# A change to a kernel

A Trainium2 kernel in Tile. Each change is traced through the code before it is run; then its result is given, and at the end why.

## The inputs

From the reference program:

~~~python
D_MODEL = 1024
BATCH = 1
SEQ = 2048
DEPTH = 1
DEC_BATCH = 8
DEC_SEQ = 16
PAST_LEN = 512
CHUNK = 64
Q_BLOCK = 128
EPS = 1e-6
D_SSD = 512
SSD_HEAD_DIM = 64
N_SSD_HEADS = D_SSD // SSD_HEAD_DIM
N_SSD_GROUPS = 2
SSD_HEADS_PER_GROUP = N_SSD_HEADS // N_SSD_GROUPS
D_STATE = 128
SSD_CONV_W = 4
SSD_CONV_DIM = D_SSD + 2 * N_SSD_GROUPS * D_STATE
D_FOX = 512
FOX_HEAD_DIM = 64
N_FOX_HEADS = D_FOX // FOX_HEAD_DIM
FOX_SCALE = FOX_HEAD_DIM ** -0.5
D_MIX = D_SSD + D_FOX
IN_COLS = D_SSD + SSD_CONV_DIM + N_SSD_HEADS + 3 * D_FOX + N_FOX_HEADS
D_FF = 2816
FFN_CONV_W = 3
kernel_name = 'hymba_ssd_fox_convffn_stream_step'
_drawn_inputs = setup_inputs
def setup_inputs(seed: int = 0) -> dict:
    key = jax.random.key(seed)
    ks = jax.random.split(key, 24)
    f32 = jnp.float32
    nrm = lambda k, shape, s=1.0: jax.random.normal(k, shape, f32) * s
    dt0 = jnp.exp(jax.random.uniform(ks[12], (DEPTH, N_SSD_HEADS), f32) * (math.log(0.1) - math.log(0.001)) + math.log(0.001))
    return {
        'x_prompt': nrm(ks[0], (BATCH, SEQ, D_MODEL)),
        'x_sample': nrm(ks[1], (DEC_BATCH, DEC_SEQ, D_MODEL)),
        'cache_fox_k': nrm(ks[2], (DEPTH, DEC_BATCH, PAST_LEN, N_FOX_HEADS, FOX_HEAD_DIM)),
        'cache_fox_v': nrm(ks[3], (DEPTH, DEC_BATCH, PAST_LEN, N_FOX_HEADS, FOX_HEAD_DIM)),
        'cache_fox_logf': jax.nn.log_sigmoid(nrm(ks[4], (DEPTH, DEC_BATCH, PAST_LEN, N_FOX_HEADS)) + 3.0),
        'state_ssd': nrm(ks[5], (DEPTH, DEC_BATCH, N_SSD_HEADS, SSD_HEAD_DIM, D_STATE), 0.5),
        'state_ssd_conv': nrm(ks[6], (DEPTH, DEC_BATCH, SSD_CONV_W - 1, SSD_CONV_DIM)),
        'state_ffn_conv': nrm(ks[7], (DEPTH, DEC_BATCH, FFN_CONV_W - 1, 2 * D_FF)),
        'norm1_g': 1.0 + nrm(ks[8], (DEPTH, D_MODEL), 0.02),
        'w_in': nrm(ks[9], (DEPTH, D_MODEL, IN_COLS), D_MODEL ** -0.5),
        'ssd_conv_w': nrm(ks[10], (DEPTH, SSD_CONV_W, SSD_CONV_DIM), SSD_CONV_W ** -0.5),
        'ssd_conv_b': nrm(ks[11], (DEPTH, SSD_CONV_DIM), 0.02),
        'ssd_dt_bias': dt0 + jnp.log(-jnp.expm1(-dt0)),
        'ssd_a_log': jnp.log(jax.random.uniform(ks[13], (DEPTH, N_SSD_HEADS), f32, 1.0, 16.0)),
        'ssd_d': 1.0 + nrm(ks[14], (DEPTH, N_SSD_HEADS), 0.1),
        'ssd_norm_g': 1.0 + nrm(ks[15], (DEPTH, D_SSD), 0.02),
        'fox_f_bias': jax.random.uniform(ks[16], (DEPTH, N_FOX_HEADS), f32, 1.0, 5.0),
        'w_out': nrm(ks[17], (DEPTH, D_MIX, D_MODEL), D_MIX ** -0.5),
        'norm2_g': 1.0 + nrm(ks[18], (DEPTH, D_MODEL), 0.02),
        'w_up': nrm(ks[19], (DEPTH, D_MODEL, 2 * D_FF), D_MODEL ** -0.5),
        'ffn_conv_w': nrm(ks[20], (DEPTH, FFN_CONV_W, 2 * D_FF), FFN_CONV_W ** -0.5),
        'ffn_conv_b': nrm(ks[21], (DEPTH, 2 * D_FF), 0.02),
        'w_down': nrm(ks[22], (DEPTH, D_FF, D_MODEL), D_FF ** -0.5),
        'final_norm_g': 1.0 + nrm(ks[23], (D_MODEL,), 0.02),
    }
def setup_inputs(seed=0):
    import zlib
    import numpy as np
    out = dict(_drawn_inputs(seed))
    spreads = {}
    factors = {'cache_fox_logf': 8.203,
     'ssd_norm_g': 3.718,
     'norm2_g': 2.874,
     'ffn_conv_b': 4.457,
     'final_norm_g': 8.437}
    for name, (base, spread) in spreads.items():
        noise = np.random.default_rng([zlib.crc32(name.encode()), seed]).standard_normal(out[name].shape)
        drawn = base * np.exp(spread * noise) if base else spread * noise
        out[name] = __import__('jax').numpy.asarray(drawn.astype(out[name].dtype))
    for name, factor in factors.items():
        out[name] = (out[name] * factor).astype(out[name].dtype)
    return out
~~~

## The kernel

This version passes the check below. Parts that the changes do not touch are left out, as marked.

~~~python
from contextlib import ExitStack
import concourse.bass as bass
import concourse.tile as tile
from concourse import mybir
from concourse.masks import make_identity
from concourse._compat import with_exitstack
F32 = mybir.dt.float32
F32R = mybir.dt.float32r
BF16 = mybir.dt.bfloat16
AF = mybir.ActivationFunctionType
ALU = mybir.AluOpType
AX = mybir.AxisListType
PSUM = bass.MemoryType.PSUM
DRAM = bass.MemoryType.DRAM
P = 128
D = 1024
KT = D // P
SEQ = 2048
NB = 8
# ... lines 20 to 22 left out
NTILE = TOK // P
SMP = NTILE - 1
# ... lines 25 to 27 left out
NFF = FF // P
# ... lines 29 to 31 left out
PAD1 = 4
PAD2 = 2
NPART = 4
# ... lines 35 to 40 left out
KB = 4
DQ = "sass"
YB = 9
WB = 6
XB = 1
QB = 4
PB = 5
WA = 3
# ... lines 49 to 54 left out
def hybrid_step(ctx: ExitStack, tc: tile.TileContext, i: dict, o: dict):
    nc = tc.nc
    V, S, G, T = nc.vector, nc.scalar, nc.gpsimd, nc.tensor
    dma, dW, dS, dA = ({"s": nc.sync, "a": nc.scalar, "g": nc.gpsimd}[x].dma_start for x in DQ)
    ctx.enter_context(nc.allow_non_contiguous_dma(reason="small layout moves"))
    dram = ctx.enter_context(tc.tile_pool(name="dram", bufs=1, space=DRAM))
# ... lines 61 to 67 left out
    mix_d = dram.tile([NTILE, P, KT, P], F32, name="mix_d")
# ... lines 69 to 72 left out
    const = ctx.enter_context(tc.tile_pool(name="const", bufs=1))
    ident = const.tile([P, P], F32, name="ident")
# ... lines 75 to 78 left out
    cb = B.enter_context(tc.tile_pool(name="cb", bufs=1, side="right"))
    ones = cb.tile([P, P], F32, name="ones")
    V.memset(ones, 1.0)
    g1c = cb.tile([P, KT], F32, name="g1c")
    nc.scalar.dma_start(g1c, i["g1c"])
    def split(src, hi, lo, heng, leng):
        if heng is S:
            S.copy(hi, src)
        else:
            heng.tensor_copy(hi, src)
        leng.tensor_sub(lo, src, hi.bitcast(F32))
    def split2(src, hi, lo, leng):
        S.copy(hi, src)
        m = src.shape[1] // 2
        for c in (slice(0, m), slice(m, 2 * m)):
            leng.tensor_sub(lo[:, c], src[:, c], hi[:, c].bitcast(F32))
    def rsq(ss, n):
        G.tensor_scalar(ss, ss, 1.0 / n, EPS, op0=ALU.mult, op1=ALU.add)
        G.tensor_tensor(ss, ss, mhalf[:, 0:ss.shape[1]], op=ALU.pow)
# ... lines 98 to 108 left out
    psb = B.enter_context(tc.tile_pool(name="psb", bufs=1, space=PSUM, side="right"))
    ap_ = A.enter_context(tc.tile_pool(name="a", bufs=1, reuse_waits="tile"))
    psa = A.enter_context(tc.tile_pool(name="psa", bufs=1, space=PSUM, reuse_waits="tile"))
    def at(shape, tag, bufs, dt=F32):
        return ap_.tile(shape, dt, tag=tag, name=tag, bufs=bufs)
# ... lines 114 to 117 left out
    def bt_(shape, tag, bufs, dt=F32):
        return bp.tile(shape, dt, tag=tag, name=tag, bufs=bufs)
# ... lines 120 to 125 left out
    def a_head(p):
        first = p == 0
        prev = wins_of[p - 1][-1] if p else None
        wins_of[p] = []
        todo = []
        for e, w in enumerate(part_windows(p)):
            todo.append((e, w, w[0] // P, 2, PAD1, i["xTw"][w[0] // 256]))
            if w[2]:
                todo.append((e, w, SMP, 1, PAD1 + w[1] - w[0], i["xTs"]))
        def load(e, w, c0, n, col, xsrc):
            xTs = []
            for kk in range(0, KT, 4):
                xT = at([P, 4, 256], "qk" if first and e and n == 2 else "xT", 2)
                dma(xT[:, :, :n * P], xsrc[:, kk:kk + 4])
                xTs.append(xT)
            return xTs
        def sizes_by_columns(n, xTs):
            sq = at([P, 2, 4, 256], "cmw", WA)
            for kk in range(2):
                S.activation(sq[:, kk, :, :n * P], xTs[kk][:, :, :n * P], AF.Square)
            pz = tpt()
            for c in range(n):
                for k in range(KT):
                    T.matmul(pz[:, c:c + 1], sq[:, k // 4, k % 4, c * P:(c + 1) * P], ones[:, 0:1], start=k == 0, stop=k == KT - 1)
            ss = at([P, 2], "ss", 4)
# ... lines 151 to 170 stand in the diff
            N = n * P
            if col == PAD1:
                W = win_width(w, PAD1)
                wt = at([P, 2, KT, W], f"nT{e}", 1, F32R)
                if not e and first:
                    V.memset(wt[:, :, :, 0:PAD1].bitcast(F32), 0.0)
                else:
                    pw, pt = wins_of[p][0] if e else prev
                    ed = PAD1 + pw[1] - pw[0]
                    V.tensor_copy(wt[:, :, :, 0:PAD1], pt[:, :, :, ed - PAD1:ed].bitcast(F32))
                wins_of[p].append((w, wt))
            wt = wins_of[p][e][1]
            pr = tpt()
            for c in range(n):
                T.matmul(pr[:, c * P:(c + 1) * P], ones, dgs[c], start=True, stop=True)
            for kk in range(0, KT, 4):
                xT = xTs[kk // 4]
                for k in range(4):
# ... lines 189 to 209 stand in the diff
        xTs = load(*todo[1])
        dgs = diagonals(ss[2:4])
        yield
        yield from rows(*todo[1], xTs, dgs)
        yield
    def gates(p, dtf):
        n = 5 if p == 0 else 4
        cs = [SMP] if p == 0 else []
        t = at([P, 5, 16], "g_t", 1)
        u = at([P, 5, 16], "g_u", 1)
        s = at([P, 5, 16], "g_s", 1)
        z = at([P, 5, 16], "g_z", 1)
        ac = at([P, 5, 16], "g_a", 1)
        t, u, s, z, ac = (x[:, :n] for x in (t, u, s, z, ac))
        V.tensor_add(t, dtf[:, :n], b16[:, None, :].to_broadcast([P, n, 16]))
# ... lines 225 to 230 stand in the diff
        V.tensor_mul(z, s, s)
# ... lines 232 to 237 stand in the diff
        ld = at([P, 5, 16], "g_ld", 1)[:, :n]
        V.tensor_mul(ld[:, :, 0:8], t[:, :, 0:8], abc[:, None, :].to_broadcast([P, n, 8]))
        V.tensor_scalar_mul(ld[:, :, 8:16], t[:, :, 8:16], -1.0)
        lf = at([P, 5, 8], "g_lf", 1)[:, :n]
        V.tensor_copy(lf, ld[:, :, 8:16])
# ... lines 243 to 248 stand in the diff
        T.matmul(pc[:, 128:192], ones, ld[:, 0:4].rearrange("p c x -> p (c x)"), start=True, stop=True)
        if p == 0:
            T.matmul(pc[:, 64:80], btri, ld[:, 4], start=True, stop=True)
            T.matmul(pc[:, 192:208], blk2, ld[:, 4], start=True, stop=True)
        ct = at([P, 2, 5, 16], "g_ct", 1)[:, :, :n]
        V.tensor_copy(ct, pc[:, 0:256].rearrange("p (a c x) -> p a c x", a=2, x=16)[:, :, :n])
        tp_ = at([P, 5, 8], "g_tp", 1)[:, :n]
        V.tensor_sub(tp_, ct[:, 1, :, 0:8], ct[:, 0, :, 0:8])
        regs = [(slice(0, 4), slice(4 * p, 4 * p + 4))] + ([(slice(4, 5), slice(SMP, SMP + 1))] if p == 0 else [])
        for a, b in regs:
            V.tensor_copy(dt_t[:, b], t[:, a, 0:8])
            V.tensor_copy(acs[:, b], ct[:, 0, a, 0:8])
# ... lines 261 to 266 stand in the diff
        pr = tpt()
        T.transpose(pr[0:8 * n, 0:P], an[:, 0:8 * n], ident)
        ar = at([40, P], "g_ar", 1)
        V.tensor_copy(ar[0:8 * n], pr[0:8 * n, 0:P])
        dS(ac_d[4 * p:4 * p + 4].rearrange("c h p -> (c h) p"), ar[0:32])
        if p == 0:
            dS(ac_d[SMP], ar[32:40])
        nf = at([P, 4, 8], "g_nf", 1)
        for c in range(4):
            V.scalar_tensor_tensor(nf[:, c], ct[:, 0, c, 8:16], -1.0, car, op0=ALU.mult, op1=ALU.subtract)
            V.tensor_add(car, car, ct[:, 1, c, 8:16])
        nh = at([P, 2, 32], "g_nh", 1, F32R)
        split(nf.rearrange("p c h -> p (c h)"), nh[:, 0], nh[:, 1], V, V)
        yield
        for a in range(2):
            pr = tpt()
            for c in range(4):
                T.transpose(pr[0:8, c * P:(c + 1) * P], nh[:, a, c * 8:(c + 1) * 8].bitcast(F32), ident)
# ... lines 285 to 293 left out
        T.matmul(pd[:, 0:64], ones, dm.rearrange("p b h -> p (b h)"), start=True, stop=True)
        S.activation(decs.rearrange("p b h -> p (b h)"), pd[:, 0:64], AF.Exp)
        clf = at([P, 512], "xT", 2)
        dma(clf[:, 0:256], i["clf"])
        pc = tpt()
        T.matmul(pc[:, 0:256], tri, clf[:, 0:256], start=True, stop=True)
        T.matmul(pc[:, 256:512], ones, clf[:, 0:256], start=True, stop=True)
        lcs = pc[:, 0:256].rearrange("p (b c h) -> p b c h", c=4, h=8)
        ltt = pc[:, 256:512].rearrange("p (b c h) -> p b c h", c=4, h=8)
        snf = at([P, 512], "xt", XB)[:, 0:256].rearrange("p (b h c) -> p b h c", h=8, c=4)
# ... lines 304 to 309 left out
        split(snf.rearrange("p b h c -> p (b h c)"), snh[:, 0], snh[:, 1], V, V)
        yield
        pr = tpt()
        for a in range(4):
            T.transpose(pr[:, a * P:(a + 1) * P], snh[:, a // 2, (a % 2) * P:(a % 2 + 1) * P].bitcast(F32), ident)
# ... lines 315 to 321 left out
        V.tensor_reduce(ow, ow8, op=ALU.add, axis=AX.X)
        V.scalar_tensor_tensor(ow, ct[:, 0, 4, 8:16], -1.0, ow, op0=ALU.mult, op1=ALU.subtract)
        owh = at([P, 2, 8], "g_owh", 1, F32R)
        split(ow, owh[:, 0], owh[:, 1], V, V)
        yield
        pr = tpt()
# ... lines 328 to 343 stand in the diff
                    a = PAD1 + (c * P if c != SMP else w[1]) - w[0]
                    for k in range(KT):
                        we = wm[k // 4][:, :, k % 4]
                        T.matmul(ps[:, :n], wt[:, 0, k, a:a + P], we[:, 0, :n], start=k == 0, stop=False)
                        T.matmul(ps[:, :n], wt[:, 0, k, a:a + P], we[:, 1, :n], start=False, stop=False)
                        T.matmul(ps[:, :n], wt[:, 1, k, a:a + P], we[:, 0, :n], start=False, stop=k == KT - 1)
                        if k == KT // 2 - 1:
# ... lines 351 to 356 stand in the diff
                vt = at([P, 256], "ev", 3)
                S.copy(vt, ps[:, 0:256])
                dS(o["v"][c][:, half * 256:(half + 1) * 256], vt)
                if half == 1:
                    V.tensor_copy(dtf[:, 4 if c == SMP else c % 4], ps[:, 256:272])
            return f
        def use_z(half):
            def f(ps, c):
                th = at([P, 256], "ev", 3)
                S.activation(th, ps[:, 0:256], AF.Tanh, scale=0.5)
                zt = at([P, 256], "ev", 3)
# ... lines 368 to 385 stand in the diff
                for k in range(KT):
                    wk = wt[:, :, k, PAD1 - pad:PAD1 - pad + W]
                    T.matmul(ps[:, :W], wc[:, 0, k, :], wk[:, 0], start=k == 0, stop=False)
                    T.matmul(ps[:, :W], wc[:, 0, k, :], wk[:, 1], start=False, stop=False)
                    T.matmul(ps[:, :W], wc[:, 1, k, :], wk[:, 0], start=False, stop=k == KT - 1)
                    if k == KT // 2 - 1:
# ... lines 392 to 397 stand in the diff
            def f(ps, w, W):
                n = w[1] - w[0]
                src = ps[:, 0:n]
                cc = slice(w[0] % 512, w[0] % 512 + n)
                S.activation(sp[:, 0, cc], src, AF.Copy, scale=sc)
                V.scalar_tensor_tensor(sp[:, 1, cc], src, sc, sp[:, 0, cc].bitcast(F32), op0=ALU.mult, op1=ALU.subtract)
                if kind:
                    kf = at([P, 256], "ev", 3)
                    S.copy(kf, src)
                    dS(kT_d[pair, :, w[0]:w[1]], kf)
                if w[2]:
                    st = at([P, 256], "ev", 3)
                    S.activation(st[:, 0:P], ps[:, W - P:W], AF.Copy, scale=sc)
                    dS((o["s_fox_kT"] if kind else qs_d)[pair], st[:, 0:P])
                if w[1] % 512:
                    return
                tt = slice(w[1] - 512, w[1])
                for e in range(2):
                    h = 2 * pair + e
                    hi, lo = (sp[e * 64:(e + 1) * 64, a].bitcast(F32) for a in range(2))
                    dS((k1_d if kind else q1_d)[h, 0, :, tt], hi if kind else lo)
                    dS((k1_d if kind else q1_d)[h, 1, :, tt], lo if kind else hi)
                    dS((k2_d if kind else q2_d)[h, 0:64, tt], hi)
            return f
        def use_x(ct):
            def f(ps, w, W):
                n = w[1] - w[0]
                ac = at([P, 384], "cac", 2)
                th = at([P, 384], "cth", 2)
                off = W - PAD1
                S.activation(ac[:, :off], ps[:, PAD1:W], AF.Identity, scale=cw1[:, ct, 3:4], bias=cw1[:, ct, 4:5])
                for j in range(3):
                    V.scalar_tensor_tensor(ac[:, 0:n], ps[:, 1 + j:1 + j + n], cw1[:, ct, j:j + 1], ac[:, 0:n],
                                           op0=ALU.mult, op1=ALU.add)
                if w[2]:
                    for j in range(3):
                        a = (3 - j) * NB
                        V.scalar_tensor_tensor(ac[:, n + a:off], ps[:, PAD1 + n:W - a], cw1[:, ct, j:j + 1], ac[:, n + a:off],
                                               op0=ALU.mult, op1=ALU.add)
                    V.tensor_add(ac[:, n:n + 24], ac[:, n:n + 24], sc1[:, ct].rearrange("p t b -> p (t b)"))
                S.activation(th[:, :off], ac[:, :off], AF.Tanh)
                V.scalar_tensor_tensor(th[:, :off], th[:, :off], 1.0, ac[:, :off], op0=ALU.add, op1=ALU.mult)
                c0 = w[0] // P
                dS(xb_d[c0:c0 + 2, :, ct, :].rearrange("c p t -> p c t"), th[:, 0:256].rearrange("p (c t) -> p c t", t=P))
                if w[2]:
                    dS(xb_d[SMP, :, ct, :], th[:, 256:384])
                    V.tensor_copy(cs1[:, ct, 3:27], ps[:, W - 24:W])
# ... lines 445 to 459 stand in the diff
    def ssd_chunk(c):
        smp = c == SMP
        xb = bt_([P, 8, P], "xb", 1)
        dma(xb, xb_d[c])
        zt = bt_([P, 512], "zt", 1)
# ... lines 465 to 470 stand in the diff
        pb = pss()
        for g in range(2):
            T.transpose(pb[:, g * P:(g + 1) * P], xb[:, 4 + g], ident)
        for g in range(2):
# ... lines 475 to 478 left out
        S.copy(bt, pb[:, 0:256])
# ... lines 480 to 486 left out
        for k in range(4):
            T.transpose(px[:, k * P:(k + 1) * P], xb[:, k], ident)
# ... lines 489 to 493 left out
        G.tensor_mul(h3(xe), h3(xd), b8(te[:, c]))
        yield
        yield
        py = pss()
        for h in range(8):
            for hf in range(2):
                T.matmul(py[hf * 64:(hf + 1) * 64, h * 64:(h + 1) * 64], sg[:, h, hf * 64:(hf + 1) * 64],
# ... lines 501 to 512 left out
        else:
            for b in range(NB):
                s0 = bt_([P, 512], "k12", KB)
                dma(s0, i["s0T"][b])
# ... lines 517 to 536 left out
        V.scalar_tensor_tensor(yt, yt, 0.5, zt, op0=ALU.mult, op1=ALU.mult)
        yield
        ss = bt_([P, 2], "ss", 2)
# ... lines 540 to 543 left out
        for g in range(2):
            gs = slice(g * 256, (g + 1) * 256)
# ... lines 546 to 554 left out
    def load_k(h, kb):
        k12 = bt_([P, 2, 528], "k12", KB, F32R)
# ... lines 557 to 560 left out
    def load_ks(h, kb):
        ks = bt_([P, 512], "ks", 3, F32R)
# ... lines 563 to 580 left out
    def s_phase(h, qb, done, rest):
# ... lines 582 to 584 left out
        for kb in range(qb + 1):
            ks = load_ks(h, kb)
# ... lines 587 to 614 left out
    late, chores, exps = [], [], []
# ... lines 616 to 620 left out
    def t_phase(h, qb, q12, yl, dn):
# ... lines 622 to 635 left out
        for kb in order:
            kk = load_k(h, kb)
            vr = load_v(h, kb)
            for jj in range(4):
# ... lines 640 to 649 left out
                first = kb == qb and jj == 0
                while len(late) >= (3 if late and late[0][0] == "first" else 2):
                    kind, a, x = late.pop(0)
                    if kind == "first":
                        a.append(psb.tile([P, 512], F32, tag="pv", name="pv", bufs=1))
# ... lines 655 to 657 left out
    def t_rest():
        while late:
            kind, a, x = late.pop(0)
# ... lines 661 to 663 left out
    def attention():
        done, rest = [], []
# ... lines 666 to 673 left out
        for n, (p, h) in enumerate(heads):
# ... lines 675 to 683 left out
            nxt = size[n + 1] if n + 1 < len(heads) else 0
            for _ in t_phase(h, p, done[n], yl, dn):
                k += 1
                if chores:
                    chores.pop(0)()
                while at_s < cum + size[n] + nxt * k // size[n] + LEAD:
                    next(ahead, None)
# ... lines 691 to 693 left out
            while len(done) <= n + 1 < len(heads):
                next(ahead, None)
        t_rest()
    def sample_attention():
        ex = bt_([P, 8, NT], "yt", 1)
        keep = bt_([P, NT], "keep", 1)
        G.affine_select(ex, bh3, pattern=[[-NT, 8], [-1, NT]], compare_op=ALU.is_ge, fill=0.0, base=0, channel_multiplier=1)
# ... lines 701 to 706 left out
        G.affine_select(e3, o3[0:8], pattern=[[-1, 8], [0, NT]], compare_op=ALU.is_equal, fill=0.0, base=0, channel_multiplier=1)
# ... lines 708 to 717 left out
        dma(qTs, qs_d.rearrange("j p t -> p j t"))
        kTs = bt_([P, 4, P], "yt", 1)
        dma(kTs, o["s_fox_kT"].rearrange("j p t -> p j t"))
        qbd = bt_([P, NB, 4, 2 * NT], "q12", QB)
        V.memset(qbd, 0.0)
        for e in range(2):
            rs = slice(e * 64, (e + 1) * 64)
            for j in range(4):
                V.tensor_copy(qbd[rs, :, j, e * NT:(e + 1) * NT], qTs[rs, j].rearrange("p (t b) -> p b t", b=NB))
        for b in range(NB):
            for a in range(2):
                dma(nfb[32 * a:32 * a + 8, 0:PAST].bitcast(F32), sf_d[a, b])
                V.tensor_copy(nfb[32 * a:32 * a + 8, PAST:], nfs[:, a].rearrange("p (t b) -> p b t", b=NB)[:, b])
            kT, vc = [], []
            for a in range(2):
                kt = bt_([P, 2, PAST + NT], "k12", KB)
                dma(kt[:, :, 0:PAST], i["ckT"][b, 2 * a:2 * a + 2].rearrange("j p k -> p j k"))
                V.tensor_copy(kt[:, :, PAST:], kTs.rearrange("p j (t b) -> p j b t", b=NB)[:, 2 * a:2 * a + 2, b])
                kT += [kt[:, 0], kt[:, 1]]
            vn = bt_([NT, 512], "yl", 2)
            dma(vn, o["v"][SMP].rearrange("(t b) d -> b t d", b=NB)[b])
            for a in range(2):
# ... lines 740 to 745 stand in the diff
                for j in range(4):
                    T.matmul(ps[e][32 * j:32 * j + 32, :HW], qbd[:, b, j], kT[j][:, cc], start=True, stop=False,
                             tile_position=(0, 32 * j))
                T.matmul(ps[e][:, :HW], eh, nfb[:, cc], start=False, stop=True)
# ... lines 750 to 756 left out
            for e in range(2):
                S.activation(pr[:, e * HW:(e + 1) * HW], ps[e][:, :HW], AF.Exp, bias=nm[:, 2:3], accum_out=nm[:, 3 + e:4 + e])
# ... lines 759 to 763 left out
            for c in range(4):
                T.transpose(pk[:, c * P:(c + 1) * P], pr[:, c * P:(c + 1) * P], ident)
            pT = bt_([P, 512], "pr", PB)
            S.copy(pT, pk)
            pk = pss()
            T.transpose(pk[0:NT, 0:P], pr[:, PAST:], ident)
# ... lines 770 to 772 left out
            pz = pss()
            for c in range(5):
                for j in range(4):
                    js = slice(j * P, (j + 1) * P)
                    T.matmul(pz[32 * j:32 * j + 32, 0:P], pT[:, c * P + 32 * j:c * P + 32 * j + 32] if c < 4 else pt5[:, 32 * j:32 * j + 32],
                             vc[c][:, js] if c < 4 else vn[:, js], start=c == 0, stop=c == 4, tile_position=(0, 32 * j))
            zs = bt_([P, 64], "zs", 2)
            V.tensor_scalar_mul(zs, pz[:, 0:64], nm[:, 6:7])
            V.scalar_tensor_tensor(zs, pz[:, 64:128], nm[:, 7:8], zs, op0=ALU.mult, op1=ALU.add)
            yield
            pk = pss()
            T.transpose(pk[0:64, 0:P], zs, ident)
            V.tensor_copy(ys.rearrange("p h (t b) -> p h t b", b=NB)[:, :, :, b], pk[0:64, 0:P].rearrange("p (h t) -> p h t", t=NT))
            yield
# ... lines 787 to 793 stand in the diff
            raws[k] = op.tile([P, D], F32, tag="raw", name="raw", bufs=2)
            dma(raws[k], i["w_out"][0, k * P:(k + 1) * P, :])
        load(0)
        load(1)
# ... lines 798 to 815 stand in the diff
        def part(e, k):
            cc = slice(e * 512, (e + 1) * 512)
            T.matmul(ps[e], mx[:, 0, k], wo[k][:, 0, cc], start=k == 0, stop=False)
            T.matmul(ps[e], mx[:, 0, k], wo[k][:, 1, cc], start=False, stop=False)
            T.matmul(ps[e], mx[:, 1, k], wo[k][:, 0, cc], start=False, stop=k == KT - 1)
        with tc.issue_after(after) if after is not None else ExitStack():
            if c >= 12 and c != SMP:
                for k in range(KT):
                    for e in range(2):
                        part(e, k)
            else:
                for e in range(2):
                    for k in range(KT):
# ... lines 829 to 834 stand in the diff
        dS(h_d[c], y)
    ys_ = {}
    nwin = []
    def prep(w, early=False):
        W = win_width(w, PAD2)
        wt = nTp.tile([P, 2, KT, W], F32R, tag="nT", name="nT")
# ... lines 841 to 847 left out
        for c in win_tiles(w):
            col = PAD2 + c * P - w[0] if c != SMP else sb
            nt = tp.tile([P, D], F32, tag="nt", name="nt")
            ss = tp.tile([P, 2], F32, tag="ss", name="ss")
            if early:
                dA(nt, h_d[c])
                for e in range(2):
                    jk = tp.tile([P, 512], F32, tag="ac0", name="ac")
                    S.activation(jk, nt[:, e * 512:(e + 1) * 512], AF.Square, accum_out=ss[:, e:e + 1])
                V.tensor_add(ss[:, 0:1], ss[:, 0:1], ss[:, 1:2])
                src = nt
            else:
                src = yp.tile([P, D], F32, tag="y", name="y")
                dA(src, h_d[c])
                ys_[c] = src
                S.activation(nt, src, AF.Square, accum_out=ss[:, 0:1])
            rsq(ss[:, 0:1], D)
            V.scalar_tensor_tensor(nt, src, ss[:, 0:1], g2B, op0=ALU.mult, op1=ALU.mult)
            for kk in range(2):
                ptt = psm.tile([P, 4, P], F32, tag="mm", name="tp")
                for k in range(4):
                    T.transpose(ptt[:, k, :], nt[:, (4 * kk + k) * P:(4 * kk + k + 1) * P], ident)
                split(ptt, wt[:, 0, 4 * kk:4 * kk + 4, col:col + P], wt[:, 1, 4 * kk:4 * kk + 4, col:col + P], S, V)
        nwin.append((w, wt))
    def load_w(src):
        raw = rp.tile([P, D], F32, tag="raw", name="raw")
        dW(raw, src)
        wr = bp3.tile([P, 2, D], F32R, tag="w", name="wr", bufs=WB)
        split(raw, wr[:, 0], wr[:, 1], S, G)
        return wr
    def up(f, wg, ht, base, w, wt):
# ... lines 879 to 882 left out
        for e in range(2):
            ct = f + e * NFF
            ps = psm.tile([P, 512], F32, tag="mm", name="mm")
            wc = wg[e].rearrange("p a (k c) -> p a k c", c=P)
            mm3(ps, lambda k: wc[:, 0, k, :], lambda k: wc[:, 1, k, :], wt, W, KT)
            ac = tp.tile([P, 512], F32, tag=f"ac{e}", name="ac")
            S.activation(ac[:, :off], ps[:, PAD2:W], AF.Identity, scale=cw2[:, ct, 2:3], bias=cw2[:, ct, 3:4])
            for j in range(2):
                V.scalar_tensor_tensor(ac[:, 0:n], ps[:, j:j + n], cw2[:, ct, j:j + 1], ac[:, 0:n], op0=ALU.mult, op1=ALU.add)
# ... lines 892 to 915 left out
    def finish(c):
        y = ys_.pop(c)
        nt = tp.tile([P, D], F32, tag="nt", name="nt")
        ss = tp.tile([P, 2], F32, tag="ss", name="ss")
        S.activation(nt, y, AF.Square, accum_out=ss[:, 0:1])
# ... lines 921 to 925 left out
    def ffn_part(x):
        part = FPARTS[x]
        tiles = [c for w in part for c in win_tiles(w)]
# ... lines 929 to 969 left out
    G.affine_select(tri, ones, pattern=[[1, P]], compare_op=ALU.is_ge, fill=0.0, base=0, channel_multiplier=-1)
# ... lines 971 to 976 left out
    G.affine_select(btri, blk2, pattern=[[1, P]], compare_op=ALU.is_ge, fill=0.0, base=0, channel_multiplier=-1)
    o3 = ones.rearrange("p (b t) -> p b t", t=NT)
    bh3 = cb.tile([P, 8, NT], F32, name="bh3")
    G.affine_select(bh3, o3, pattern=[[-NT, 8], [0, NT]], compare_op=ALU.is_ge, fill=0.0, base=0, channel_multiplier=1)
    G.affine_select(bh3, bh3, pattern=[[NT, 8], [0, NT]], compare_op=ALU.is_ge, fill=0.0, base=NT - 1, channel_multiplier=-1)
    identb = cb.tile([P, P], BF16, name="identb")
    V.tensor_copy(identb, ident)
    maskT = cb.tile([P, P], BF16, name="maskT")
    V.memset(maskT, 0.0)
    G.affine_select(maskT, maskT, pattern=[[-1, P]], compare_op=ALU.is_ge, fill=NEG, base=0, channel_multiplier=1)
    cw1 = cb.tile([P, 8, 5], F32, name="cw1")
    dma(cw1, i["cw1"])
    V.tensor_scalar_mul(cw1, cw1, 0.5)
    b16 = cb.tile([P, 16], F32, name="b16")
    dma(b16[:, 0:8], i["ssd_dt_bias"][0:1, :].to_broadcast([P, 8]))
    dma(b16[:, 8:16], i["fox_f_bias"][0:1, :].to_broadcast([P, 8]))
    abc = cb.tile([P, 8], F32, name="abc")
    dma(abc, i["ssd_a_log"][0:1, :].to_broadcast([P, 8]))
    S.activation(abc, abc, AF.Exp)
    V.tensor_scalar_mul(abc, abc, -1.0)
    dbc = cb.tile([P, 8], F32, name="dbc")
    dma(dbc, i["ssd_d"][0:1, :].to_broadcast([P, 8]))
    ngB = cb.tile([P, 512], F32, name="ngB")
    dma(ngB, i["ssd_norm_g"][0:1, :].to_broadcast([P, 512]))
# ... lines 1001 to 1013 left out
    s1 = at([P, 512], "xt", XB)[:, 0:192].rearrange("p (k t b) -> p k t b", k=8, b=NB)
    dma(s1, i["st1"])
# ... lines 1016 to 1024 left out
    def constant_rows():
# ... lines 1026 to 1028 left out
        for row, v in ((q2_d[:, 64:66], 0), (q2_d[:, 66:68], 1), (k2_d[:, 66:68], 0)):
            for c in range(4):
                dma(row.rearrange("h r k -> r h k")[:, :, c * 512:(c + 1) * 512], cst[:, v:v + 1].to_broadcast([2, H, 512]))
    def chain(*gs):
        for g in gs:
            yield from g
    def chunks(*cs):
        return chain(*(ssd_chunk(c) for c in cs))
    def part_steps(p):
        body = bodies[p]
        hd = a_head(p + 1) if p + 1 < NPART else None
# ... lines 1040 to 1046 stand in the diff
            return
        next(hd)
        yield ("wait", 1)
        next(hd)
        yield ("wait", 3)
        next(hd)
        yield ("wait", 1)
        next(hd)
        bodies.append(a_body(p + 1))
        for c in bodies[p + 1]:
            if c is None:
                return
            yield c
    def out_steps():
# ... lines 1061 to 1068 stand in the diff
        nonlocal tp, op, pso
        tp = F.enter_context(tc.tile_pool(name="t3", bufs=2, reuse_waits="tile"))
# ... lines 1071 to 1085 stand in the diff
        n = hold = 0
        stage, credit = 0, 0.0
        gen = part_steps(0)
        side, given, total, cnt, side_p = None, 0, 0, 0, -1
        for u in att:
            if u is None:
                credit += 3.0
            else:
                if u != side_p:
                    for _ in side or ():
                        pass
                    side_p = u
                    f, total = sides[u]
# ... lines 1099 to 1101 left out
                while given < total * cnt // (32 * (u + 1)):
                    next(side, None)
                    given += 1
                if hold:
                    hold -= 1
                    continue
                if gen is not None:
                    start = fill[stage - 1][2] if stage else 0
# ... lines 1110 to 1115 stand in the diff
                elif isinstance(c, tuple):
                    hold = c[1]
                else:
                    credit -= c
        for _ in side:
            pass
        if gen is not None:
            for _ in gen:
                pass
    B.close()
    one = F.enter_context(tc.tile_pool(name="o3", bufs=1, side="right", reuse_waits="tile"))
    g2B = one.tile([P, D], F32, name="g2B")
    dA(g2B, i["norm2_g"][0:1, :].to_broadcast([P, D]))
    yp = F.enter_context(tc.tile_pool(name="y3", bufs=YB, side="right", reuse_waits="tile"))
    nTp = F.enter_context(tc.tile_pool(name="nT2", bufs=2, side="right", reuse_waits="tile"))
    psm = F.enter_context(tc.tile_pool(name="psm3", bufs=5, space=PSUM, side="right", reuse_waits="tile"))
    for w, cs in zip(FPARTS[0], ((11, 12, 13), (14, 15))):
        prep(w, True)
        for c in cs:
            for _ in out_proj(c, None if c >= 12 else pv_ins[-1]):
                pass
    gfB = one.tile([P, D], F32, name="gfB")
    dA(gfB, i["final_norm_g"].rearrange("(a d) -> a d", a=1).to_broadcast([P, D]))
    cw2 = one.tile([P, 2 * NFF, 4], F32, name="cw2")
    dA(cw2, i["cw2"])
    s2 = tp.tile([P, 2 * NFF, 2, NB], F32, tag="nt", name="s2")
    dA(s2, i["st2"])
# ... lines 1143 to 1151 left out
    rp = F.enter_context(tc.tile_pool(name="r3", bufs=3, reuse_waits="tile"))
# ... lines 1153 to 1157 left out
def _lay_in(x):
    import numpy as np
    x = {k: np.asarray(v) for k, v in x.items()}
    def tiles_cm(w):
        n = w.shape[1] // P
        return w.reshape(KT, P, n, P).transpose(2, 1, 0, 3)
    def tiles_tm(w):
        return w.reshape(KT, P, w.shape[1]).transpose(1, 0, 2)
    w = x["w_in"][0]
    xs = x["x_sample"].transpose(1, 0, 2).reshape(P, D)
    xp = x["x_prompt"][0]
    a = {
        "xr": np.concatenate([xp, xs]).reshape(NTILE, P, D),
        "xTw": xp.reshape(8, 256, KT, P).transpose(0, 3, 2, 1),
        "xTs": xs.reshape(P, KT, P).transpose(2, 1, 0),
        "w_cm": np.concatenate([tiles_cm(w[:, C_Q:C_K]), tiles_cm(w[:, C_K:C_V]), tiles_cm(w[:, C_X:C_DT])]).reshape(16, P, D),
        "w_tm0": tiles_tm(np.concatenate([w[:, C_V + 256:C_F], w[:, C_DT:C_Q], w[:, C_F:]], axis=1)),
        "w_tm": np.stack([tiles_tm(w[:, c:c + 256]) for c in (C_V, C_Z, C_Z + 256)]),
# ... lines 1176 to 1226 left out
~~~

## The check

Each version is built for the chip and then run in the instruction-level simulator with its race detector on. The run must end, and the outputs must be finite and agree with the reference within bounds. A version can fail by a data race, a semaphore race, a deadlock, NaN or inf, wrong values, a read of memory that it has not written, or a refusal by the build. The simulator fills memory that was never written with NaN and refuses most reads of bytes that still belong to an earlier tile. Tile gives a tile its slot at its first write; tiles of one tag take their slots in the order in which the code first writes them, while other ready work may be reordered; a deadlock over slots is found when the kernel is built.

## Change 1, to the kernel above

~~~diff
--- before.py
+++ after.py
@@ -151,20 +151,18 @@
             V.tensor_scalar(ss[:, 0:n], pz[:, 0:n], 1.0 / D, EPS, op0=ALU.mult, op1=ALU.add)
             G.tensor_tensor(ss[:, 0:n], ss[:, 0:n], mhalf[:, 0:n], op=ALU.pow)
             return [ss[:, c:c + 1] for c in range(n)]
-        def sizes(c):
-            ss = at([P, 2], "ss", 4)
-            for hf in range(2):
-                xt = at([P, 512], "xt", XB)
-                dA(xt, i["xr"][c][:, hf * 512:(hf + 1) * 512])
-                S.activation(xt, xt, AF.Square, accum_out=ss[:, hf:hf + 1])
-            V.tensor_add(ss[:, 0:1], ss[:, 0:1], ss[:, 1:2])
-            rsq(ss[:, 0:1], D)
-            return ss[:, 0:1]
+        def half_row(n):
+            xt = at([P, 512], "xt", XB)
+            dma(xt, i["xr"][todo[0][2] + n // 2][:, n % 2 * 512:(n % 2 + 1) * 512])
+            return xt
         def diagonals(ss):
             dgs = []
             for x in ss:
                 dg = at([P, P], "dg", 2)
-                S.activation(dg, ident, AF.Identity, scale=x)
+                if first:
+                    V.tensor_scalar_mul(dg, ident, x)
+                else:
+                    S.activation(dg, ident, AF.Identity, scale=x)
                 dgs.append(dg)
             return dgs
         def rows(e, w, c0, n, col, xsrc, xTs, dgs):
@@ -189,21 +187,41 @@
                     V.scalar_tensor_tensor(xT[:, k, :N], xT[:, k, :N], g1c[:, kk + k:kk + k + 1], pr[:, :N],
                                            op0=ALU.mult, op1=ALU.mult)
                 split(xT[:, :, :N], wt[:, 0, kk:kk + 4, col:col + N], wt[:, 1, kk:kk + 4, col:col + N], S,
-                      V if kk else G)
+                      V if kk or first else G)
                 if not kk:
                     yield
         if first:
             for t in todo:
                 xTs = load(*t)
-                dgs = diagonals(sizes_by_columns(t[3], xTs))
+                if t is todo[0]:
+                    wload()
+                    wload()
+                ss = sizes_by_columns(t[3], xTs)
+                if t is todo[0]:
+                    wsplit()
+                dgs = diagonals(ss)
                 yield
                 for _ in rows(*t, xTs, dgs):
                     pass
+                if t is todo[0]:
+                    wsplit()
                 yield
             return
         xTs = load(*todo[0])
-        ss = [sizes(todo[0][2] + c) for c in range(4)]
-        yield
+        xt = half_row(0)
+        yield
+        ss = []
+        for n in range(8):
+            if n % 2 == 0:
+                x = at([P, 2], "ss", 4)
+            S.activation(xt, xt, AF.Square, accum_out=x[:, n % 2:n % 2 + 1])
+            if n < 7:
+                xt = half_row(n + 1)
+            if n % 2:
+                V.tensor_add(x[:, 0:1], x[:, 0:1], x[:, 1:2])
+                rsq(x[:, 0:1], D)
+                ss.append(x[:, 0:1])
+            yield
         dgs = diagonals(ss[0:2])
         yield
         yield from rows(*todo[0], xTs, dgs)
@@ -225,6 +243,7 @@
         V.tensor_scalar_mul(t[:, :, 8:16], t[:, :, 8:16], -1.0)
         S.activation(u, t, AF.Abs)
         S.activation(u, u, AF.Exp, scale=-1.0)
+        yield
         V.tensor_scalar_add(s, u, 2.0)
         V.reciprocal(s, s)
         V.tensor_mul(s, s, u)
@@ -232,6 +251,7 @@
         V.tensor_scalar_mul(ac, z, 1.0 / 17)
         for m in (15, 13, 11, 9, 7, 5, 3):
             V.scalar_tensor_tensor(ac, ac, 1.0 / m, z, op0=ALU.add, op1=ALU.mult)
+        yield
         V.scalar_tensor_tensor(ac, ac, 1.0, s, op0=ALU.add, op1=ALU.mult)
         V.tensor_scalar_max(t, t, 0.0)
         V.scalar_tensor_tensor(t, ac, 2.0, t, op0=ALU.mult, op1=ALU.add)
@@ -243,6 +263,7 @@
         dS(o["logf"][:, 4 * p:4 * p + 4], lf[:, 0:4])
         if p == 0:
             dS(o["logf"][:, SMP], lf[:, 4])
+        yield
         yield
         pc = tpt()
         T.matmul(pc[:, 0:64], tri, ld[:, 0:4].rearrange("p c x -> p (c x)"), start=True, stop=True)
@@ -261,6 +282,7 @@
             S.activation(te[:, b], tp_[:, a], AF.Exp)
             S.activation(ea[:, b], ct[:, 0, a, 0:8], AF.Exp)
         S.activation(dec[:, 4 * p:4 * p + 4], ct[:, 1, 0:4, 0:8], AF.Exp)
+        yield
         yield
         an = at([P, 40], "g_an", 1)
         V.tensor_copy(an[:, 0:8 * n].rearrange("p (c h) -> p c h", h=8), ct[:, 0, :, 0:8])
@@ -328,16 +350,48 @@
         for a in range(2):
             T.transpose(pr[0:8, a * P:(a + 1) * P], owh[:, a].bitcast(F32), ident)
         V.tensor_copy(nfs, pr[0:8, 0:256].rearrange("p (a t) -> p a t", a=2))
+    def queue_of_weights():
+        q = []
+        for p in range(NPART):
+            for x in ("v1", 0, "v0", 4, 1, 5, 2, 6, 3, 7, 8, "z0", 9, "z1", 10, 11, 12, 13, 14, 15):
+                if isinstance(x, int):
+                    q.append((i["w_cm"][x], None))
+                else:
+                    src, n = {"v1": (i["w_tm0"], 272), "v0": (i["w_tm"][0], 256), "z0": (i["w_tm"][1], 256),
+                              "z1": (i["w_tm"][2], 256)}[x]
+                    q += [(src[:, 4 * e:4 * e + 4], n) for e in range(2)]
+        return q
+    wq, raws, tiles, used = queue_of_weights(), [], [], [0]
+    def wload():
+        src, n = wq[len(raws)]
+        raw = at([P, 4 * 272], "craw", 2)
+        raw = raw[:, 0:D].rearrange("p (k c) -> p k c", c=P) if n is None else raw[:, 0:4 * n].rearrange("p (k c) -> p k c", c=n)
+        dma(raw, src.rearrange("p (k c) -> p k c", c=P) if n is None else src)
+        raws.append(raw)
+    def wsplit():
+        j = len(tiles)
+        n = wq[j][1]
+        if n is None:
+            we = at([P, 2, KT, P], "cmw", WA, F32R)
+        else:
+            we = at([P, 2, 4, n], "cmw", WA, F32R)
+        split2(raws[j], we[:, 0], we[:, 1], G)
+        tiles.append(we)
+    def pump():
+        if len(tiles) < len(raws) and len(tiles) - used[0] < WA:
+            wsplit()
+        while len(raws) < len(wq) and len(raws) - len(tiles) < 2:
+            wload()
+    def need(n):
+        while len(tiles) < used[0] + n:
+            if len(raws) == len(tiles):
+                wload()
+            wsplit()
+        return tiles[used[0]:used[0] + n]
     def a_body(p):
         wins = wins_of[p]
-        def proj_tm(src, n, use):
-            wm = []
-            for e in range(2):
-                raw = at([P, 4, 272], "craw", 2)
-                dW(raw[:, :, :n], src[:, 4 * e:4 * e + 4])
-                we = at([P, 2, 4, 272], "cmw", WA, F32R)
-                split2(raw[:, :, :n], we[:, 0, :, :n], we[:, 1, :, :n], G)
-                wm.append(we)
+        def proj_tm(n, use):
+            wm = need(2)
             for w, wt in wins:
                 for c in win_tiles(w):
                     ps = mmt()
@@ -351,6 +405,7 @@
                             yield 1.45
                     use(ps, c)
                     yield 1.45
+            used[0] += 2
         dtf = at([P, 5, 16], "dtf", 1)
         def use_v(half):
             def f(ps, c):
@@ -368,18 +423,8 @@
                 V.scalar_tensor_tensor(zt, th, 1.0, ps[:, 0:256], op0=ALU.add, op1=ALU.mult)
                 dS(z_d[c][:, half * 256:(half + 1) * 256], zt)
             return f
-        yield from proj_tm(i["w_tm0"], 272, use_v(1))
-        gs = gates(p, dtf)
-        next(gs)
-        yield from proj_tm(i["w_tm"][0], 256, use_v(0))
-        def load_cm(ct):
-            raw = at([P, 4 * 272], "craw", 2)
-            dW(raw[:, 0:D], i["w_cm"][ct])
-            wc = at([P, 2, KT, P], "cmw", WA, F32R)
-            split2(raw[:, 0:D].rearrange("p (k c) -> p k c", c=P), wc[:, 0], wc[:, 1], G)
-            return wc
-        def proj_cm(ct, use, pad):
-            wc = load_cm(ct)
+        def proj_cm(use, pad):
+            wc, = need(1)
             for w, wt in wins:
                 W = win_width(w, PAD1) - PAD1 + pad
                 ps = mmt()
@@ -392,6 +437,7 @@
                         yield W * 0.0055
                 use(ps, w, W)
                 yield W * 0.0055
+            used[0] += 1
         def use_qk(kind, pair):
             sc = 0.125 if kind == 0 else 1.0
             sp = at([P, 2, 512], "qk", 2, F32R)
@@ -445,15 +491,27 @@
                 if w[1] == SEQ:
                     V.tensor_copy(cs1[:, ct, 0:3], ps[:, W - 3:W])
             return f
-        for pair in range(4):
-            for ct, kind in ((pair, 0), (4 + pair, 1)):
-                next(gs, None)
-                yield from proj_cm(ct, use_qk(kind, pair), 0)
+        yield from proj_tm(272, use_v(1))
+        gs = gates(p, dtf)
+        def rest():
+            yield from proj_cm(use_qk(0, 0), 0)
+            yield from proj_tm(256, use_v(0))
+            yield from proj_cm(use_qk(1, 0), 0)
+            for pair in range(1, 4):
+                yield from proj_cm(use_qk(0, pair), 0)
+                yield from proj_cm(use_qk(1, pair), 0)
+        for c in rest():
+            next(gs, None)
+            yield c
+        for _ in gs:
+            pass
         yield None
-        for ct in range(8):
-            yield from proj_cm(8 + ct, use_x(ct), PAD1)
-        yield from proj_tm(i["w_tm"][1], 256, use_z(0))
-        yield from proj_tm(i["w_tm"][2], 256, use_z(1))
+        yield from proj_cm(use_x(0), PAD1)
+        yield from proj_tm(256, use_z(0))
+        yield from proj_cm(use_x(1), PAD1)
+        yield from proj_tm(256, use_z(1))
+        for ct in range(2, 8):
+            yield from proj_cm(use_x(ct), PAD1)
         if p == NPART - 1:
             dS(o["conv1"], cs1)
         yield None
@@ -465,6 +523,8 @@
         dma(zt, z_d[c])
         sg = bt_([P, 8, P], "sg", 1)
         dma(sg.rearrange("p h l -> p (h l)"), ac_d[c:c + 1].rearrange("c h p -> c (h p)").to_broadcast([P, D]))
+        yield
+        yield
         for h in range(8):
             S.activation(sg[:, h], sg[:, h], AF.Relu, scale=-1.0, bias=acs[:, c, h:h + 1])
         S.activation(sg, sg, AF.Exp, scale=-1.0)
@@ -740,6 +800,7 @@
                 vt = bt_([P, 2, 528], "k12", KB)
                 dma(vt[:, :, 0:512], i["cv"][b, a * 256:(a + 1) * 256].rearrange("(c p) d -> p c d", p=P))
                 vc += [vt[:, 0], vt[:, 1]]
+            yield
             ps = [pss(), pss()]
             for e in range(2):
                 cc = slice(e * HW, (e + 1) * HW)
@@ -787,7 +848,7 @@
         for h in range(H):
             dS(mix_d[SMP, (h % 2) * 64:(h % 2 + 1) * 64, 4 + h // 2, :], ys[:, h])
     tp = op = pso = None
-    wo = []
+    wo, ready = [], []
     def out_weights():
         raws = {}
         def load(k):
@@ -798,18 +859,26 @@
         yield ("wait", 3)
         for k in range(KT):
             w = op.tile([P, 2, D], F32R, tag="wo", name="wo", bufs=KT)
-            with tc.issue_after(exps[-1]):
-                split2(raws[k], w[:, 0], w[:, 1], G)
+            split(raws[k], w[:, 0], w[:, 1], G, G)
             wo.append(w)
             if k + 2 < KT:
                 load(k + 2)
             yield ("wait", 2)
-    def out_proj(c, after=None):
+    def out_rows(c):
         mr = op.tile([P, KT, P], F32, tag="raw", name="raw", bufs=2)
+        parts = [slice(0, KT - 1), slice(KT - 1, KT)] if 12 <= c < 16 else [slice(0, KT)]
+        for ks in parts:
+            dA(mr[:, ks], mix_d[c][:, ks])
+        yield
         mx = op.tile([P, 2, KT, P], F32R, tag="mx", name="mx", bufs=2)
-        for ks in ([slice(0, KT - 1), slice(KT - 1, KT)] if 12 <= c < 16 else [slice(0, KT)]):
-            dA(mr[:, ks], mix_d[c][:, ks])
+        for ks in parts:
             split(mr[:, ks], mx[:, 0, ks], mx[:, 1, ks], S, V)
+        yield mx
+    def out_proj(c, after=None, mx=None, nxt=None):
+        if mx is None:
+            g = out_rows(c)
+            next(g)
+            mx = next(g)
         y = op.tile([P, D], F32, tag="y", name="y", bufs=1)
         dA(y, i["xr"][c])
         ps = [pso.tile([P, 512], F32, tag="dn", name="dn") for _ in range(2)]
@@ -829,6 +898,8 @@
                         part(e, k)
                         if k % 2:
                             yield 1.36
+                        if e and k == 4 and nxt is not None:
+                            ready.append(next(nxt))
         for e in range(2):
             cc = slice(e * 512, (e + 1) * 512)
             V.tensor_add(y[:, cc], y[:, cc], ps[e])
@@ -1040,7 +1111,7 @@
         for k, c in enumerate(body):
             if c is None:
                 break
-            if k in (12, 40) and hd:
+            if hd and (k >= 8 and k % 2 == 0 and k <= 24 or k == 40):
                 next(hd)
             yield c
         if not hd:
@@ -1061,8 +1132,17 @@
         A.close()
         open_out()
         yield from out_weights()
-        for c in [SMP] + list(range(11)):
-            yield from out_proj(c)
+        cs = [SMP] + list(range(11))
+        g = out_rows(cs[0])
+        next(g)
+        yield ("wait", 3)
+        mx = next(g)
+        for n, c in enumerate(cs):
+            g = out_rows(cs[n + 1]) if n + 1 < len(cs) else None
+            if g:
+                next(g)
+            yield from out_proj(c, None, mx, g)
+            mx = ready.pop() if g else None
     F = ExitStack()
     O = ExitStack()
     def open_out():
@@ -1071,15 +1151,16 @@
         op = O.enter_context(tc.tile_pool(name="op", bufs=1, reuse_waits="tile"))
         pso = O.enter_context(tc.tile_pool(name="pso", bufs=3, space=PSUM, reuse_waits="tile"))
     fill = [(0, 157.0, 20), (1, 140.0, 80), (2, 140.0, 172), (3, 69.0, 216), (4, 132.0, 318)]
-    sides = {0: (sample_attention, 5 * NB + 1), 1: (lambda: chunks(SMP, 0, 1, 2), 49), 2: (lambda: chunks(3, 4, 5, 6, 7), 51),
-             3: (lambda: chunks(*range(8, 16)), 81)}
-    with tc.manual_schedule(engines={nc.tensor.engine}):
+    sides = {0: (sample_attention, 6 * NB + 1), 1: (lambda: chunks(SMP, 0, 1), 45), 2: (lambda: chunks(2, 3, 4, 5, 6), 61),
+             3: (lambda: chunks(*range(7, 16)), 109)}
+    with tc.manual_schedule(engines={e.engine for e in (T, V, S, G)}):
         bodies = [a_body(0)]
         for k, c in enumerate(bodies[0]):
             if c is None:
                 break
             if k < 4:
                 next(head0)
+            pump()
             if k == 12:
                 constant_rows()
         att = attention()
@@ -1110,6 +1191,8 @@
                     credit += fill[stage][1] / (fill[stage][2] - start)
             while gen is not None and credit > 0 and not hold:
                 c = next(gen, None)
+                if stage < 4:
+                    pump()
                 if c is None:
                     stage += 1
                     gen = (part_steps(stage) if stage < NPART else out_steps()) if stage < len(fill) else None
~~~

### Trace

1. The diff in order.
 - `sizes` becomes `half_row` (tag `xt`, XB=1, DMA on `dma`). In part 0 `diagonals` moves to V and the low half of the split moves from G to V.
 - The first head now calls `wload` twice and `wsplit` twice. Later heads spread the sums of squares over 8 yields.
 - `gates` gains yields.
 - New weight queue: `wq`, `raws`, `tiles`, `used`, `pump`, `need`, on tags `craw` (2) and `cmw` (WA).
 - `proj_tm` and `proj_cm` take tiles from `need`; the projection order changes.
 - `ssd_chunk` and `sample_attention` gain yields.
 - `out_weights` splits on G alone. `out_rows` is separated from `out_proj`, tags `raw` and `mx` (2 each).
 - `part_steps` advances `hd` at other k; `sides` counts change.
 - `manual_schedule` now covers T, V, S and G. `pump()` is called in the part-0 loop and the main loop.

2. `half_row`. One `xt` slot: trip n=0 squares xt in place, then `half_row(1)` refills it; the middle trip n=3 closes x for rows 2 and 3; at n=7 no load follows. `x` is allocated at n=0,2,4,6, four tiles in four `ss` slots, all kept until `diagonals(ss[2:4])`. Each refill's DMA waits for an activation already issued. This closes.

3. Do the new yields match the `next(hd)` calls? A later head yields 1, then 8, then 1 after `diagonals`, 1 in `rows`, 1 after the second `diagonals`, 1 in `rows`, 1 at the end: 14. Calls: k=8,10,...,24 is 9, k=40 is 1, and 4 follow the body: 14. The body's second half has at least 6+2 `proj_cm` (two windows, 2 yields each, 32) and two `proj_tm` (4 tiles, 2 yields each, 16), so k reaches 40. The rows that overwrite `nT0` still come in the 11th call, after the body's last read. The counts agree.

4. Does the queue order match the consumers? Queue: v1, 0, v0, 4, 1, 5, 2, 6, 3, 7, 8, z0, 9, z1, 10 to 15. Consumers: v1, q0, v0, k0, then q and k for pairs 1 to 3, x0, z0, x1, z1, x2 to x7. `use_x(ct)` meets weight 8+ct. Each `tm` entry gives two tiles and `need(2)` takes two. Values line up.

5. The `cmw` slots in part 0. WA = 3. Besides the weight tiles, `sq = at([P, 2, 4, 256], "cmw", WA)` in `sizes_by_columns` takes a slot of that tag. For the first part, `todo` has two windows and one sample entry (part 0 carries the sample: `cs = [SMP] if p == 0`, `n = 5 if p == 0`), three entries, each with two yields, so 6 in all. The loop over `bodies[0]` makes four bare `next(head0)` calls at k=0..3. The earlier calls are in left-out lines, but their number is bounded: `wins_of[0]` gets its first window only in the second call, and `proj_tm` iterates it before k=0, so at least two; six yields allow at most two before the four bare calls. So t0 is done beforehand, t1 runs at k=0 and 1, t2 at k=2 and 3.

6. Running it by hand.
 - t0: two `wload`s, sq0 takes a slot, `wsplit` gives we0, `pz` matmuls free sq0, the second `wsplit` gives we1. Now `raws`=2, `tiles`=2, `used`=0.
 - Body: `need(2)` returns we0 and we1 for v1. Half of the first tile's matmuls are issued, yield.
 - k=0: `next(head0)` writes sq1 in the third slot, and its `pz` matmuls read it. `pump()`: `len(tiles) < len(raws)` is 2<2, false; two `wload`s give `raws`=4.
 - k=1: t1's rows. `pump()`: 2<4 and `len(tiles) - used[0] < WA` is 2-0<3, true. `wsplit` writes we2 (q0's weights) into the slot sq1 has freed. `tiles`=3.
 - k=2: `next(head0)` runs t2's `sizes_by_columns`, whose `S.activation(sq[...], ..., AF.Square)` needs a fourth `cmw` tile.

7. Can any of the three slots come free for sq2? we0 and we1 are read by `T.matmul(ps[:, :n], wt[:, 0, k, a:a + P], we[:, 0, :n], ...)` for every tile of every window. v1 covers five tiles with two yields each, ten yields; at k=2 only the second tile is under way. The remaining reads of we0 and we1 follow in code order. we2 is read only by `proj_cm(use_qk(0, 0), 0)`, later still.

8. Could the Tensor engine do those later matmuls first? T is in `manual_schedule`, as it was before, so the `pz` matmuls of t2, `T.matmul(pz[:, c:c + 1], sq[...], ones[:, 0:1], ...)`, stand ahead of the remaining v1 matmuls. The `pz` matmuls read sq2; sq2 waits for the release of we0, we1 or we2; every such release needs a matmul behind the `pz` ones. The Trainium skill's tensor page says MATMULs start and complete in program order, so no reordering on the chip opens this.

9. Could we2 be placed after sq2 instead? Tiles of one tag are first written in code order, and we2's `S.copy` in `split2` stands at k=1, before sq2's square at k=2. S is now manually scheduled too. The guard in `pump` counts only weight tiles against WA and does not count sq. In the version before, v0's and q0's weights were first split after v1 had been issued, so sq1 and sq2 shared the third slot. The cycle is real and independent of timing.

10. Remaining places. In `out_rows`, the next tile's `mr` is loaded and its `mx` split at k=4 of e=1, with two slots each: current and next, and the one before has had its matmuls issued. It closes. G accepts the `tensor_copy` and `tensor_sub` in `split(..., G, G)`, all in SBUF. V's diagonal takes an SBUF [P,1] scalar, legal. The new side totals drop no step, since leftovers are drained by `for _ in side`.

11. Forecast: the `cmw` cycle in part 0 is met while slots are assigned at build, on every schedule, before any output exists. The rest appears sound. The expected failure is a deadlock over slots.

Verdict before the run: it deadlocks (chance of passing: 6 in 100).

### Result

The version deadlocked.

~~~text
DeadlockException: Deadlock detected!
Tile xT_719 (needed by I-720, InstDMACopy from kernel.py::319) is waiting for a slot of tag 'xT' (without tag= or offset=, a tile's tag is its name) of pool 'a' (bufs=2); all of that tag's slots are held by xT_325, xT_327.
Tile cmw_329 (needed by I-330, InstActivation from kernel.py::145) is waiting for a slot of tag 'cmw' (without tag= or offset=, a tile's tag is its name) of pool 'a' (bufs=3); all of that tag's slots are held by cmw_134, cmw_159, cmw_306.
Tile craw_490 (needed by I-491, InstDMACopy from kernel.py::369) is waiting for a slot of tag 'craw' (without tag= or offset=, a tile's tag is its name) of pool 'a' (bufs=2); all of that tag's slots are held by craw_271, craw_310.
If the tiles on a line above must be live at the same time, raise bufs= for their tag or give some of them another tag.
  line 1306, in kernel: with _tile.TileContext(nc, schedule_with_timeline_sim=True) as tc:
~~~

## Trying a fix

Steps 6 to 9 found this: cmw_329 is sq2, held out by we0, we1 and we2 (cmw_134, cmw_159, cmw_306). The craw_490 and xT_719 lines follow from that wait. The repair tried here keeps `pump()` from taking the third slot until the last square of `head0` stands.

~~~diff
--- before.py
+++ after.py
@@ -1161,5 +1161,6 @@
             if k < 4:
                 next(head0)
-            pump()
+            else:
+                pump()
             if k == 12:
                 constant_rows()
~~~

With no `pump()` at k=0 to 3, sq1 and sq2 use the third slot in turn beside we0 and we1. From k=4 on, only weights use `cmw`, and the guard counts them. No `need` falls before k=4. The remaining risk is a hidden wait, chiefly on `k12`: the new yield in `sample_attention` holds all four slots. By the counts of `sides`, `load_k` appears to miss that moment, but left-out lines decide it. Chance of passing: 77 in 100.

The patched version passed the check.

The run confirms that keeping `pump()` out of k=0 to 3 clears the deadlock, and that the feared wait on `k12` does not stop the build; the patched version was not run on a chip. The forecast's "No `need` falls before k=4" is false: v1's `need(2)` runs before k=0, on tiles already split. The fault is cured. The patch puts off the split of q0's weights from k=1 to k=5, and with it the harmless `wload` calls from k=0 to k=4; both still come before v1's ten yields are over. The guard in `pump` still counts weights only.

## Why change 1 failed

When a tile of a tag is first written, a slot of that tag must be free, or be held by a tile whose last read or write does not itself wait for that write. The guard `len(tiles) - used[0] < WA` counts weight tiles only, while `sq` takes the same tag. Before the change no weight was split between the first use of v1's weights and the last of the first head's squares, so the order of the code kept the third slot for `sq`.

On a chip. The build stops while the instructions are being ordered, so no program exists and nothing reaches a chip.

The trace in hindsight. Step 2 is false where it keeps all four `ss` tiles until `diagonals(ss[2:4])`: the first two are last read by `diagonals(ss[0:2])`, which does not change its conclusion. Its "rows 2 and 3" are half-rows, the two halves of the second tile. Steps 6 to 9 decided it, and they hold. Step 5 rested on the left-out earlier `next(head0)` calls, bounded there to two by the count of six yields; the message agrees with that count. The recounts hold: 14 yields against 9+1+4 calls, and at least 32+16 steps in the second half (part 0, with five tiles, has 32+20). Step 9's reading of the guard is borne out by the patched version, which only delays `pump` until the four head steps are over. No second fault showed. The trace did not foresee the xT and craw lines, which are consequences. Step 10 did not weigh the new yield in `sample_attention`, across which all four `k12` tiles are held; the run shows no deadlock from it.

To carry over. When a change prefetches tiles under a guard that compares its own count with a tag's `bufs`, list every other tile that takes that tag, and check that, where the code first writes such a tile, the guarded tiles do not hold every slot for readers that stand later in a fixed engine order.
